# A change to a kernel

A Trainium2 kernel in Tile for eight cores. Each change is traced through the code before it is run; then its result is given, and at the end why.

## The inputs

From the reference program:

~~~python
D_MODEL = 2048
BATCH = 1
SEQ = 256
DEPTH = 2
N_MIXERS = 2
N_HEADS = 16
HEAD_DIM = D_MODEL // N_HEADS
DSA_KV_HEADS = 4
DSA_GROUP = N_HEADS // DSA_KV_HEADS
IDX_HEADS = 16
IDX_DIM = 128
TOPK_MAX = 256
Q_BLOCK = 128
D_FF = 5632
CONV_WIDTH = 3
ROPE_THETA = 10000.0
NORM_EPS = 1e-6
N_A_LAYERS = (DEPTH + 1) // 2
N_B_LAYERS = DEPTH // 2
DSA_Q_COLS = N_HEADS * HEAD_DIM
DSA_KV_COLS = DSA_KV_HEADS * HEAD_DIM
DSA_QI_COLS = IDX_HEADS * IDX_DIM
DSA_KI_COLS = IDX_DIM
DSA_WI_COLS = IDX_HEADS
DSA_IN_COLS = DSA_Q_COLS + 2 * DSA_KV_COLS + DSA_QI_COLS + DSA_KI_COLS + DSA_WI_COLS
kernel_name = "hybrid_stickbreaking_dsa_convffn"
_drawn_inputs = setup_float32
def setup_float32(seed: int = 0) -> dict:
    key = jax.random.key(0)
    ks = jax.random.split(key, 16)
    f32 = jnp.float32
    def nrm(k, shape, fan_in):
        return jax.random.normal(k, shape, f32) * (fan_in ** -0.5)
    def gain(k, shape):
        return 1.0 + 0.02 * jax.random.normal(k, shape, f32)
    return {
        "x": jax.random.normal(ks[0], (BATCH, SEQ, D_MODEL), f32),
        "attn_norm_g": gain(ks[1], (DEPTH, D_MODEL)),
        "ffn_norm_g": gain(ks[2], (DEPTH, D_MODEL)),
        "sb_w_qkv": nrm(ks[3], (N_A_LAYERS, D_MODEL, 3 * N_HEADS * HEAD_DIM), D_MODEL),
        "sb_w_o": nrm(ks[4], (N_A_LAYERS, N_HEADS * HEAD_DIM, D_MODEL), N_HEADS * HEAD_DIM),
        "dsa_w_in": nrm(ks[5], (N_B_LAYERS, D_MODEL, DSA_IN_COLS), D_MODEL),
        "dsa_q_norm_g": gain(ks[6], (N_B_LAYERS, HEAD_DIM)),
        "dsa_k_norm_g": gain(ks[7], (N_B_LAYERS, HEAD_DIM)),
        "dsa_ik_norm_g": gain(ks[8], (N_B_LAYERS, IDX_DIM)),
        "dsa_w_o": nrm(ks[9], (N_B_LAYERS, N_HEADS * HEAD_DIM, D_MODEL), N_HEADS * HEAD_DIM),
        "ffn_w_up": nrm(ks[10], (DEPTH, D_MODEL, 2 * D_FF), D_MODEL),
        "ffn_conv_w": nrm(ks[11], (DEPTH, CONV_WIDTH, 2 * D_FF), CONV_WIDTH),
        "ffn_conv_b": 0.01 * jax.random.normal(ks[12], (DEPTH, 2 * D_FF), f32),
        "ffn_w_down": nrm(ks[13], (DEPTH, D_FF, D_MODEL), D_FF),
    }
def setup_float32(seed=0):
    import zlib
    import numpy as np
    out = dict(_drawn_inputs(seed))
    spreads = {}
    factors = {'dsa_q_norm_g': 8.0, 'dsa_k_norm_g': 8.0, 'dsa_ik_norm_g': 3.512, 'ffn_conv_b': 3.808}
    for name, (base, spread) in spreads.items():
        noise = np.random.default_rng([zlib.crc32(name.encode()), seed]).standard_normal(out[name].shape)
        drawn = base * np.exp(spread * noise) if base else spread * noise
        out[name] = __import__('jax').numpy.asarray(drawn.astype(out[name].dtype))
    for name, factor in factors.items():
        out[name] = (out[name] * factor).astype(out[name].dtype)
    return out
def setup_inputs():
    return {k: jnp.asarray(v).astype(jnp.bfloat16) for k, v in setup_float32(0).items()}
~~~

## The kernel

This version passes the check below. Parts that the changes do not touch are left out, as marked.

~~~python
import math
import numpy as np
import concourse.bass as bass
from concourse import mybir
F32 = mybir.dt.float32
BF = mybir.dt.bfloat16
FP = mybir.dt.float16
ALU = mybir.AluOpType
ACT = mybir.ActivationFunctionType
AX = mybir.AxisListType
G = [list(range(8))]
AGB = 4
K1 = 5
EPS = 1e-6
NEG = -1.0e30
SC = 1.0 / math.sqrt(128.0)
def input_shard_spec():
    eight = ("core_a", "core_b", "hbm")
    return {
        "sb_w_o": (None, None, eight),
        "dsa_w_o": (None, None, eight),
        "ffn_w_down": (None, None, eight),
    }
# ... lines 24 to 37 left out
def kernel(tc, ins, outs):
# ... lines 39 to 46 left out
    with es:
# ... lines 48 to 52 left out
        def bank(name):
            return pp.tile([128, 512], F32, name=name, tag="mm", bufs=5)
        def small(name, dt=F32):
            return pp.tile([128, 2048 // mybir.dt.size(dt)], dt, name=name, tag="sm", bufs=3)
        wz = ap_.tile([128, 128], BF, name="wz", tag="dg", bufs=2)
        nc.gpsimd.memset(wz[:], 0.0)
        wps = bank("warm")
        def warm(n):
            for _ in range(n):
                nc.tensor.matmul(wps[:, 0:128], wz[:], wz[:], start=True, stop=True)
        warm(24)
        x_d = ins["x"][0]
        xt = [ap_.tile([128, 2048], BF, name=f"xt{t}", tag="four", bufs=2) for t in range(2)]
        gst = cp.tile([25, 128], BF, name="gst")
        cst = cp.tile([128, 8 * 128 + 256], F32, name="cst")
        idb = cp.tile([128, 128], BF, name="idb")
        wqkv_d = ins["sb_w_qkv"][0]
        wbig = wp.tile([128, 16, 768], BF, name="wqkv", tag="win", bufs=1)
        def lqkv(j, eng, k0=0, k1=16):
            eng.dma_start(
                out=wbig[:, k0:k1, j * 256 : (j + 1) * 256],
                in_=wqkv_d[k0 * 128 : k1 * 128, bass.ds(pid * 256 + j * 2048, 256)].rearrange("(k p) c -> p k c", p=128),
            )
# ... lines 76 to 87 left out
        xo_t = ap_.tile([128, 2, 256], BF, name="xo_t", tag="k1", bufs=K1)
        nc.sync.dma_start(out=xo_t[:], in_=x_d[:, bass.ds(pid * 256, 256)].rearrange("(b p) f -> p b f", p=128))
        def load_wo(name, eng):
            w = wp.tile([128, 16, 256], BF, name=name, tag="wo", bufs=1)
            eng.dma_start(out=w[:], in_=ins[name][0].rearrange("(k p) c -> p k c", p=128))
            return w
# ... lines 94 to 100 left out
        cstg = ap_.tile([11, 8, 128], BF, name="cstg", tag="t2", bufs=4)
# ... lines 102 to 121 left out
        def load_up(l):
            w = wp.tile([128, 16, 1408], BF, name=f"up{l}", tag="up", bufs=1)
            u_d = ins["ffn_w_up"][l]
            eng, p_ = (nc.scalar, pida) if l == 0 else (nc.sync, pid)
            def part(d0, half, c0, n, k0=0, k1=16):
                off = p_ * 704 + half * 5632 + c0
                eng.dma_start(
                    out=w[:, k0:k1, d0 : d0 + n],
                    in_=u_d[k0 * 128 : k1 * 128, bass.ds(off, n)].rearrange("(k p) c -> p k c", p=128),
                )
            def chunk(c, half):
                if half == 0:
                    part(c * 352, 0, c * 352, 352)
                elif c == 0:
                    part(768, 1, 0, 352)
                else:
                    part(1120, 1, 352, 288)
                    part(704, 1, 640, 64)
# ... lines 140 to 153 left out
        def gate_on(eng, cell, fn):
            (eng.copy if eng is nc.scalar else eng.tensor_copy)(cell, epst[0:1, :])
            fn()
        def load_down(l):
            eng = nc.scalar if l == 0 else nc.sync
            d = ins["ffn_w_down"][l].rearrange("(r q) c -> r q c", q=704)
            w = wp.tile([128, 8, 5, 256], BF, name=f"dn{l}", tag="dn", bufs=1)
            m = wp.tile([128, 8, 256], BF, name=f"dnm{l}", tag="dnm", bufs=1)
            def chunk(c):
                if c < 4:
                    for r in (2 * c, 2 * c + 1):
                        eng.dma_start(out=w[:, r], in_=d[r, 0:640, :].rearrange("(i p) c -> p i c", p=128))
                else:
                    for u in range(2):
                        eng.dma_start(out=m[u * 64 : u * 64 + 64], in_=d[:, 640:704, :].rearrange("r p c -> p r c"))
# ... lines 169 to 177 left out
        epst = cp.tile([128, 1], F32, name="epst")
        nc.gpsimd.memset(epst[:], EPS)
        mine = cp.tile([128, 8], F32, name="mine")
        nc.sync.dma_start(out=mine[:], in_=own_d[bass.ds(pid, 1), :].to_broadcast([128, 8]))
        lneps = cp.tile([128, 1], F32, name="lneps")
        nc.gpsimd.memset(lneps[:], math.log(EPS))
        idh = cp.tile([128, 128], FP, name="idh")
        gp = cp.tile([128, 25], F32, name="gp")
# ... lines 186 to 188 left out
        def at(shape, dt, name, tag, bufs):
            return ap_.tile(shape, dt, name=name, tag=tag, bufs=bufs)
        turn = [0]
        def stream():
            turn[0] += 1
            return turn[0] % 3
        def exchange(dst, src, prep, ns=4200):
            with tc.collective(replica_groups=G, shared_outs=[dst], sems=1, stream=stream()) as cc:
                (recv,) = cc.sems
                prep()
                inc = cc.remote_dma_broadcast_einops(dst, src, remote_sem=recv, repeat="R p f -> S p R f")
                cc.wait_inc(recv, inc, acquire=[dst], expected_ns=ns)
        class Several:
            def __init__(self, dsts):
                self.dsts, self.n, self.inc = dsts, 0, 0
            def __enter__(self):
                self.cm = tc.collective(replica_groups=G, shared_outs=self.dsts, sems=len(self.dsts), stream=stream())
                self.cc = self.cm.__enter__()
                return self
            def __exit__(self, *a):
                return self.cm.__exit__(*a)
            def send(self, src, ns=3500, part=None, last=True):
                dst, sem = self.dsts[self.n], self.cc.sems[self.n]
                self.inc += self.cc.remote_dma_broadcast_einops(
                    dst if part is None else part, src, remote_sem=sem, repeat="R p f -> S p R f"
                )
                if last:
                    self.cc.wait_inc(sem, self.inc, acquire=[dst], expected_ns=ns)
                    self.n, self.inc = self.n + 1, 0
        def mms(ps, pairs, start=True, stop=True):
            n = len(pairs)
            for i, (l, r) in enumerate(pairs):
                nc.tensor.matmul(ps, l, r, start=start and i == 0, stop=stop and i == n - 1)
        def split(dst_hi, dst_lo, src):
            nc.scalar.copy(dst_hi, src)
            nc.vector.tensor_tensor(dst_lo, src, dst_hi, ALU.subtract)
        def rstd_diag(rs, name, act=False):
            dg = at([128, 128], F32, f"dg_{name}", "dg", 2)
            if act:
                nc.scalar.activation(dg[:], ident, ACT.Copy, scale=rs)
            else:
                nc.vector.tensor_scalar(dg[:], ident, rs, None, ALU.mult)
            return dg
        def bcast_rstd(rs, name, act=False, dg=None):
            if dg is None:
                dg = rstd_diag(rs, name, act)
            ps = small(f"bcp_{name}")
            nc.tensor.matmul(ps[:, 0:128], ones, dg[:], start=True, stop=True)
            bc = at([128, 128], F32, f"bc_{name}", "bc", 3)
            (nc.scalar.copy if act else nc.vector.tensor_copy)(bc[:], ps[:, 0:128])
            return bc
        def rstd_col(ss, name):
            rs = at([128, 1], F32, f"rs_{name}", "rs", 4)
            nc.scalar.activation(rs[:], ss, ACT.Ln, bias=epst[:], scale=1.0 / 2048.0)
            nc.scalar.activation(rs[:], rs[:], ACT.Exp, scale=-0.5)
            return rs
        def go(g, n=1):
            for _ in range(n):
                next(g)
        def fin(g):
            for _ in g:
                pass
# ... lines 251 to 254 left out
        def enter_t(tb, q):
            if (tb, q) == (0, 3):
                ps = pp.tile([128, 1024], BF, name="xtp03", tag="mm", bufs=5)
            else:
                ps = small(f"xtp{tb}{q}", BF)
            xps[tb, q] = ps
            for i in range(4):
                k = q * 4 + i
                nc.tensor.transpose(ps[:, i * 128 : (i + 1) * 128], xt[tb][:, k * 128 : (k + 1) * 128], idb[:])
        def enter_e(tb, q):
            if h0[tb] is None:
                h0[tb] = at([128, 2, 16, 128], FP, f"h0_{tb}", "ag", AGB)
            h, ps = h0[tb], xps.pop((tb, q))
            for i in range(4):
                k = q * 4 + i
                nc.scalar.activation(h[:, 0, k, :], ps[:, i * 128 : (i + 1) * 128], ACT.Copy, scale=gp[:, k : k + 1])
            for i in range(4):
                k = q * 4 + i
                nc.vector.scalar_tensor_tensor(
                    h[:, 1, k, :], ps[:, i * 128 : (i + 1) * 128], gp[:, k : k + 1], h[:, 0, k, :], ALU.mult, ALU.subtract
                )
        def enter_s(tb):
            ss = at([128, 1], F32, f"ss0_{tb}", "ss", 2)
            junk = at([128, 2048], BF, f"junk{tb}", "ag", AGB)
            nc.scalar.activation(junk[:], xt[tb][:], ACT.Square, accum_out=ss[:])
            rc0[tb] = rstd_col(ss[:], f"l0{tb}")
        def enter_bc(tb):
            bc0[tb] = bcast_rstd(rc0[tb][:], f"l0{tb}")
        gsw = cp.tile([128, 3], F32, name="gsw")
        tabc = cp.tile([128, 2, 2, 2, 128], FP, name="tabc")
        tabi = cp.tile([128, 2, 2, 128], F32, name="tabi")
        cvp = cp.tile([128, 8, 12], F32, name="cvp")
# ... lines 287 to 343 left out
        def v0(tb):
            h = h0[tb]
            psv = bank(f"vps{tb}")
            mms(psv[:, 0:256], [(h[:, pr, k, :], wbig[:, k, 512:768]) for pr, k in rhs0])
            v = at([128, 2, 256], FP, f"v{tb}", "v0", 2)
            nc.scalar.activation(v[:, 0, :], psv[:, 0:256], ACT.Copy, scale=rc0[tb][:])
            nc.vector.scalar_tensor_tensor(v[:, 1, :], psv[:, 0:256], rc0[tb][:], v[:, 0, :], ALU.mult, ALU.subtract)
            vv[tb] = v
        O = [None, None]
        def attn0(tb):
            nst = tb + 1
            W = nst * 128
            def t2(name):
                return at([128, 2, 256], F32, f"{name}{tb}", "t2", 4)
# ... lines 358 to 408 left out
        def wo(tb, w, npr, name):
            ps = [bank(f"wo_{name}{f}") for f in range(2)]
            for f in range(2):
                mms(
                    ps[f][:, 0:128],
                    [(w[:, k, f * 128 : f * 128 + 128], O[tb](k, pr)) for k in range(16) for pr in range(npr)],
                )
            return [p[:, 0:128] for p in ps]
        def wo_half(tb, w, name, f, parts):
            ps = bank(f"wo_{name}{f}")
            mms(ps[:, 0:128], [(w[:, k, f * 128 : f * 128 + 128], O[tb](k, 0)) for k in range(16)])
            parts.append(ps[:, 0:128])
        def send_x2(parts, gcol, tb, name, pair, mid0, mid1=None):
# ... lines 422 to 453 left out
            def acc(k, pr):
                f = k % 2
                o = (k // 2) * (n + 2 * f) + pr * 128
                return e16[f][:, o : o + 128]
            R = {"acc": acc, "two": True}
            def recv():
                ss = at([128, 1], F32, f"ss_{name}", "ss", 2)
                s8 = at([128, 8], F32, f"s8_{name}", "m8", 2)
                nc.scalar.activation(s8[:], evs[1][:, :, n // 2], ACT.Copy, accum_out=ss[:])
                R["rs"] = rstd_col(ss[:], name)
                R["dg"] = rstd_diag(R["rs"][:], name, True)
            def recv_bc():
                R["bc"] = bcast_rstd(R["rs"][:], name, True, R["dg"])
            R["recv"], R["recv_bc"] = recv, recv_bc
            return R
        def send_x(parts, gcol, tb, name, pair, mid=None, act=False):
# ... lines 470 to 493 left out
            def acc(k, pr):
                o = (k // 2) * st_ + pr * 256 + (k % 2) * 128
                return e16[:, o : o + 128]
            R = {"acc": acc}
            def recv():
                ss = at([128, 1], F32, f"ss_{name}", "ss", 2)
                if act:
                    s8 = at([128, 8], F32, f"s8_{name}", "m8", 2)
                    nc.scalar.activation(s8[:], ev[:, :, nf // 2], ACT.Copy, accum_out=ss[:])
                else:
                    nc.vector.tensor_reduce(ss[:], ev[:, :, nf // 2], AX.X, ALU.add)
                R["rs"] = rstd_col(ss[:], name)
            def recv_bc():
                R["bc"] = bcast_rstd(R["rs"][:], name, act)
            R["recv"], R["recv_bc"] = recv, recv_bc
            return R
        halos = [cp.tile([128, 11, 2], F32, name="halo0")]
        halo1 = cp.tile([128, 11, 2], FP, name="halo1")
        HB = {0: 0, 1: 1, 5: 2, 6: 3, 2: 4, 3: 5, 7: 6, 8: 7, 10: 8, 4: 9, 9: 10}
        ncb = cp.tile([128, 11], F32, name="ncb")
        PIECES = [((0, 1), (5, 2), (3, 4)), ((0, 1), (2, 3), (5, 4))]
# ... lines 515 to 520 left out
            def lhs(k, j):
                if j == 10:
                    return ws[:, k, 640:768]
                o = (j // 5) * 768 + (j % 5) * 128
                return ws[:, k, o : o + 128]
            def slot(i):
                if i == 5 or i == 2:
                    return 1, int(i == 2)
                return (0 if i < 2 else 2), (i in (1, 4)) * npr
            def piece(i):
                pi, s0 = slot(i)
                if pi not in src:
                    src[pi] = at([128, 4, 128], FP, f"pc{l}{tb}{pi}", "pc", 2)
                return src[pi], s0
            def at_unit(q, fn):
                later.setdefault(q, []).append(fn)
# ... lines 537 to 554 left out
            def stage2(q, j, ut, c, w):
                nc.vector.scalar_tensor_tensor(c[:], ut[:, 1:129], w(1), c[:], ALU.mult, ALU.add)
                nc.vector.scalar_tensor_tensor(c[:], ut[:, 0:128], w(0), c[:], ALU.mult, ALU.add)
                if j < 5:
                    gate(j, c[:], 128)
                elif j < 10:
                    glu(q, j - 5, cv[j][:], 128)
                else:
                    gate(5, c[0:64, :], 64)
                    vs = at([64, 128], F32, f"vs{l}{tb}", "lo", 1)
                    nc.scalar.copy(vs[:], c[64:128, :])
                    at_unit(q + 2, lambda: glu(q + 1, 5, vs[:], 64))
            def gate(i, g, np_):
                s = at([128, 128], F32, f"s{l}{tb}{i}", "sl", 3)
                se = s[0:np_, :]
                nc.scalar.activation(se, g, ACT.Exp, scale=-1.0)
                nc.scalar.activation(se, se, ACT.Ln, bias=1.0)
                nc.scalar.activation(se, se, ACT.Exp, scale=-1.0)
                sg[i] = (s, g)
            def glu(q, i, v, np_):
                s, g = sg.pop(i)
                se = s[0:np_, :]
                p, s0 = piece(i)
                nc.vector.tensor_tensor(se, se, g, ALU.mult)
                if npr == 1 and np_ == 128:
                    nc.vector.tensor_tensor(p[:, s0, :], se, v, ALU.mult)
                else:
                    nc.vector.tensor_tensor(se, se, v, ALU.mult)
                    nc.scalar.copy(p[0:np_, s0, :], se)
                    at_unit(q + 2, lambda: low_part(i, s, p, s0, np_))
                if i in (1, 2):
                    at_unit(q + 2, lambda: gather(i - 1, lambda: None))
            def low_part(i, s, p, s0, np_):
                if np_ == 128:
                    nc.vector.tensor_tensor(p[:, s0 + 1, :], s[:], p[:, s0, :], ALU.subtract)
                else:
                    nc.vector.tensor_tensor(s[0:64, :], s[0:64, :], p[0:64, s0, :], ALU.subtract)
                    nc.scalar.copy(p[64:128, s0, :], s[0:64, :])
            def gather(pi, prep):
                n = 2 * npr if pi != 1 else npr + 1
                t = piece(PIECES[l][pi][0])[0]
                ev = at([128, 8, n, 128], FP, f"pv{l}{tb}{pi}", "ag", AGB)
                exchange(ev[:].rearrange("p r s t -> p r (s t)"), t[:, 0:n, :].rearrange("p s t -> p (s t)"), prep)
                res.append((ev, n))
            def vec(q):
                if q == 0:
                    R["recv"]()
                    R["recv_bc"]()
                stage1(q, q >= 9)
                for fn in later.pop(q, []):
                    fn()
                if q >= 9:
                    for fn in later.pop(q + 1, []):
                        fn()
            for q, j in enumerate(order):
                pso = bank(f"up{l}{tb}{q}")[:, 0:128]
                psb[j] = pso
                mms(pso, [(lhs(k, j), acc(k, pr)) for k in range(16) for pr in range(npr)])
                if q < 10:
                    vec(q)
                    yield
            def prep():
                vec(10)
                for q in range(11, 15):
                    for fn in later.pop(q, []):
                        fn()
            gather(2, prep)
            yield
        dgw = cp.tile([128, 11, 3, 128], FP, name="dgw")
        def diag(j):
            for x in range(3):
                nc.scalar.activation(dgw[:, j, x, :], ident, ACT.Copy, scale=cvp[:, 3 + x, j : j + 1])
        class Up1:
            def __init__(self, tb, R, ws, res):
                self.tb, self.R, self.ws, self.res = tb, R, ws, res
                self.src = {}
            def slot(self, i):
                pi = 0 if i < 2 else (1 if i < 4 else 2)
                if pi not in self.src:
                    self.src[pi] = at([128, 2, 128], FP, f"pd{self.tb}{pi}", "pc" if pi < 2 else "pd", 2 if pi < 2 else 1)
                return self.src[pi], ({5: 0, 4: 1}[i] if pi == 2 else i % 2)
            def mm(self, Gs, split=False):
                banks = [bank(f"up1{self.tb}{G[0]}") for G in Gs]
                self.mm_to(Gs, banks, split)
                return banks
            def mm_to(self, Gs, banks, split=False, only=None):
                acc, ws = self.R["acc"], self.ws
                steps = [range(0, 16, 2), range(1, 16, 2)] if split else [range(16)]
                for u, ks in enumerate(steps):
                    for G, ps in zip(Gs, banks):
                        for n, j in enumerate(G):
                            if only is not None and n not in only:
                                continue
                            o = 640 if j == 10 else (j // 5) * 768 + (j % 5) * 128
                            mms(
                                ps[:, n * 128 : n * 128 + 128],
                                [(ws[:, k, o : o + 128], acc(k, 0)) for k in ks],
                                u == 0 and (n == 0 or not split),
                                u == len(steps) - 1 and (n == len(G) - 1 or not split),
                            )
            def ev(self, G, ps):
                n, tb = len(G), self.tb
                ut = at([128, 4, 130], FP, f"ug{tb}{G[0]}", "ug", 4)
                bc = bc3(self.R["bc"][:], n)
                nc.vector.tensor_tensor(
                    ut[:, 0:n, 2:130], ps[:, 0 : n * 128].rearrange("p (a b) -> p a b", a=n), bc, ALU.mult
                )
                st = HB[G[1]] - HB[G[0]] if n > 1 else 1
                h = halo1[:, HB[G[0]] : HB[G[0]] + (n - 1) * st + 1 : st, :]
                if tb == 0:
                    nc.vector.memset(ut[:, 0:n, 0:2], 0.0)
                    nc.vector.tensor_copy(h, ut[:, 0:n, 128:130])
                else:
                    nc.vector.tensor_copy(ut[:, 0:n, 0:2], h)
                return ut
            def cv(self, G, ut):
                if self.tb == 0:
                    cs = []
                    for n, j in enumerate(G):
                        c = at([128, 128], F32, f"c1{self.tb}{j}", "cv", 4)
                        nc.scalar.activation(c[:], ut[:, n, 2:130], ACT.Copy, scale=cvp[:, 5, j : j + 1])
                        cs.append(c)
                    for n, j in enumerate(G):
                        for x in range(2):
                            nc.vector.scalar_tensor_tensor(
                                cs[n][:], ut[:, n, x : x + 128], cvp[:, 3 + x, j : j + 1], cs[n][:], ALU.mult, ALU.add
                            )
                    return lambda n, p0=0, p1=128: cs[n][p0:p1, :]
                c = small(f"cv1{self.tb}{G[0]}")
                for n, j in enumerate(G):
                    mms(c[:, n * 128 : n * 128 + 128], [(dgw[:, j, x, :], ut[:, n, x : x + 128]) for x in range(3)])
                return lambda n, p0=0, p1=128: c[p0:p1, n * 128 : n * 128 + 128]
            def gate(self, G, c):
                ng = sum(1 for j in G if j < 5 or j == 10)
                if ng == 0:
                    return
                s = at([128, 2, 128], F32, f"sg{self.tb}{G[0]}", "t2", 4)
                m = 64 if G[0] == 10 and ng == 1 else 128
                for n in range(ng):
                    j = G[n]
                    mj = 64 if j == 10 else 128
                    nc.scalar.activation(s[0:mj, n, :], c(n, 0, mj), ACT.Exp, bias=ncb[0:mj, j : j + 1], scale=-1.0)
                    if mj == 64 and ng > 1:
                        nc.scalar.copy(s[64:128, n, :], ident[64:128, :])
                nc.scalar.activation(s[0:m, 0:ng, :], s[0:m, 0:ng, :], ACT.Ln, bias=1.0)
                nc.scalar.activation(s[0:m, 0:ng, :], s[0:m, 0:ng, :], ACT.Exp, scale=-1.0)
                return s
            def gate2(self, G, c, s, sg):
                ng = sum(1 for j in G if j < 5 or j == 10)
                for n in range(ng):
                    j = G[n]
                    mj = 64 if j == 10 else 128
                    nc.vector.scalar_tensor_tensor(
                        s[0:mj, n, :], c(n, 0, mj), cvp[0:mj, 7, j : j + 1], s[0:mj, n, :], ALU.add, ALU.mult
                    )
                    sg[5 if j == 10 else j] = s[0:mj, n, :]
                    if j == 10:
                        vs = at([64, 128], F32, f"vs1{self.tb}", "lo", 1)
                        nc.scalar.activation(vs[:], c(n, 64, 128), ACT.Identity, bias=cvp[64:128, 7, 10:11])
                        p, s0 = self.slot(5)
                        nc.vector.tensor_tensor(p[0:64, s0, :], s[0:64, n, :], vs[:], ALU.mult)
                        nc.vector.memset(p[64:128, s0, :], 0.0)
            def val(self, G, c, sg):
                for n, j in enumerate(G):
                    if 5 <= j < 10:
                        p, s0 = self.slot(j - 5)
                        nc.vector.scalar_tensor_tensor(
                            p[:, s0, :], c(n), cvp[:, 7, j : j + 1], sg.pop(j - 5), ALU.add, ALU.mult
                        )
            def gather(self, pi, prep):
                prep()
                ev = tail_ev[self.tb * 3 + pi]
                tail.send(self.src[pi][:].rearrange("p s t -> p (s t)"), 3000)
                self.res.append((ev, 2))
        tail = tail_ev = None
        def up1_packed(U):
            groups = [[0, 1, 5, 6], [2, 3, 7, 8], [10, 4, 9]]
            ps = []
            for n, G in enumerate(groups[:2]):
                ps.append(U.mm([G])[0])
                if n == 0:
                    U.R["recv"]()
                    U.R["recv_bc"]()
                yield
            ps.append(bank(f"up1{U.tb}g2"))
            U.mm_to(groups[2:], ps[2:], only=(0,))
            yield
            U.mm_to(groups[2:], ps[2:], only=(1, 2))
            yield
            uts = [U.ev(G, p) for G, p in zip(groups[:2], ps)]
            cs = [U.cv(groups[0], uts[0])]
            yield
            uts.append(U.ev(groups[2], ps[2]))
            ss = [U.gate(groups[0], cs[0])]
            yield
            for pi, G in enumerate(groups):
                U.slot(PIECES[1][pi][0])
                if pi > 0:
                    cs.append(U.cv(G, uts[pi]))
                    ss.append(U.gate(G, cs[pi]))
                def prep():
                    sg = {}
                    U.gate2(G, cs[pi], ss[pi], sg)
                    U.val(G, cs[pi], sg)
                U.gather(pi, prep)
                if pi > 0:
                    yield
        def up1_stream(U):
            groups = [[10], [0, 5], [1, 6], [2, 7], [3, 8], [4], [9]]
            send = {2: 0, 4: 1, 6: 2}
            sg, ps, us, cs, ss = {}, {}, {}, {}, {}
            def ev(n):
                us[n] = U.ev(groups[n], ps[n])
            def cv(n):
                cs[n] = U.cv(groups[n], us[n])
                ss[n] = U.gate(groups[n], cs[n])
            def back(n):
                U.gate2(groups[n], cs[n], ss[n], sg)
                U.val(groups[n], cs[n], sg)
                if n in send:
                    U.gather(send[n], lambda: None)
            def mm(n):
                ps[n] = U.mm([groups[n]])[0]
            ps[0], ps[1] = U.mm(groups[:2], True)
            U.R["recv"]()
            U.R["recv_bc"]()
            yield
            mm(2)
            ev(0)
            ev(1)
            cv(0)
            yield
            cv(1)
            mm(3)
            ev(2)
            back(0)
            yield
            cv(2)
            back(1)
            yield
            mm(4)
            ev(3)
            cv(3)
            back(2)
            mm(5)
            ev(4)
            cv(4)
            back(3)
            mm(6)
            ev(5)
            cv(5)
            back(4)
            ev(6)
            yield
            cv(6)
            back(5)
            back(6)
            yield
        def wslots(l, pi, r, npr):
            w, m = DN[l]
            out_ = []
            sl = 0
            for i in PIECES[l][pi]:
                if i == 5:
                    out_.append((sl, m[:, r, :]))
                    sl += 1
                else:
                    for pr in range(npr):
                        out_.append((sl, w[:, r, i, :]))
                        sl += 1
            return out_
        def down0(tb, res, parts):
            ps = [bank(f"dn{tb}{f}") for f in range(2)]
            for pi in range(3):
                ev, n = res[pi]
                for f in range(2):
                    mms(
                        ps[f][:, 0:128],
                        [
                            (w[:, f * 128 : f * 128 + 128], ev[:, r, s, :])
                            for r in range(8)
                            for s, w in wslots(0, pi, r, 2)
                        ],
                        start=pi == 0,
                        stop=pi == 2,
                    )
                    if pi == 2:
                        parts.append(ps[f][:, 0:128])
                        yield
                if pi < 2:
                    yield
        qi, ki, wic = [None, None], [None, None], [None, None]
        q1, k1, v1 = [[None, None], [None, None]], [None, None], [None, None]
        def swap_rope(ps, tb, slot, name):
            sw = at([128, 128], F32, f"sw_{name}", "r5", 4)
            nc.scalar.copy(sw[0:64, :], ps[64:128, :])
            nc.scalar.copy(sw[64:128, :], ps[0:64, :])
            t1 = at([128, 128], F32, f"t1_{name}", "r5", 4)
            if slot is None:
                ct_, st_ = cosT[:, tb * 128 : tb * 128 + 128], sinT[:, tb * 128 : tb * 128 + 128]
            else:
                ct_, st_ = tabi[:, tb, 0, :], tabi[:, tb, 1, :]
            nc.vector.tensor_tensor(t1[:], ps, ct_, ALU.mult)
            nc.vector.tensor_tensor(sw[:], sw[:], st_, ALU.mult)
            nc.vector.tensor_tensor(t1[:], t1[:], sw[:], ALU.add)
            return t1
        def head_sq(ps, name):
            sq = at([128, 128], F32, f"hsq_{name}", "r5", 4)
            nc.scalar.activation(sq[:], ps, ACT.Square)
            return sq
        def head_ss(sq, n):
            sp_ = small("hss")
            nc.tensor.matmul(sp_[:, 0 : n * 128], ones, sq, start=True, stop=True)
            return sp_
        def head_rms(sp_, n, R, r):
            e2 = R["e2"][:] if n == 1 else bc3(R["e2"][:], n)
            sp3 = sp_[:, 0 : n * 128]
            if n > 1:
                sp3 = sp3.rearrange("p (a b) -> p a b", a=n)
            nc.vector.scalar_tensor_tensor(r, sp3, 1.0 / 128.0, e2, ALU.mult, ALU.add)
            nc.scalar.activation(r, r, ACT.Ln)
            nc.scalar.activation(r, r, ACT.Exp, scale=-0.5)
            return r
        kp2 = [(k, pr) for k in range(16) for pr in range(2)]
        def idx(tb, R, pay_out):
            acc = R["acc"]
            nst = tb + 1
            W = nst * 128
            sets = [kp2]
            if "two" in R:
                sets = [[(k, pr) for k, pr in kp2 if k % 2 == f] for f in range(2)]
            ns_ = len(sets)
            psw = small(f"wi{tb}")
            ps = bank(f"ip{tb}")
            pk = ps[:, 0:128]
            pq = [None, None]
            def wi_part(u):
                mms(psw[:, 0:16], [(acc(k, pr), win[:, k, 384:400]) for k, pr in sets[u]], start=u == 0, stop=u == ns_ - 1)
            def ki_pairs(u):
                return [(win[:, k, 256:384], acc(k, pr)) for k, pr in sets[u]]
            def qi_part(hh, u):
                if u == 0:
                    pq[hh] = bank(f"iq{tb}{hh}")[:, 0:128]
                mms(
                    pq[hh],
                    [(win[:, k, hh * 128 : hh * 128 + 128], acc(k, pr)) for k, pr in sets[u]],
                    start=u == 0,
                    stop=u == ns_ - 1,
                )
            if ns_ == 2:
                wi_part(0)
                mms(pk, ki_pairs(0), stop=False)
                qi_part(0, 0)
                yield
                qi_part(1, 0)
                yield
            u = ns_ - 1
            wi_part(u)
            R["recv"]()
            yield
            wc = at([128, 2], F32, f"wic{tb}", "wi", 2)
            wm = at([128, 2, 8], F32, f"wim{tb}", "wim", 2)
            nc.vector.tensor_tensor(wm[:], psw[:, 0:16].rearrange("p (r h) -> p h r", h=2), mine[:].unsqueeze(1).to_broadcast([128, 2, 8]), ALU.mult)
            nc.vector.tensor_reduce(wc[:], wm[:], AX.X, ALU.add)
            kis = ki_pairs(u)
            two = "two" in R
            def bc_e2(when):
                if when == 0:
                    R["recv_bc"]()
                else:
                    e2 = at([128, 128], F32, f"e2_{tb}", "b2", 2)
                    nc.scalar.activation(e2[:], R["bc"][:], ACT.Ln)
                    nc.scalar.activation(e2[:], e2[:], ACT.Exp, bias=lneps[:], scale=-2.0)
                    R["e2"] = e2
            cutp = len(kis) - 12
            mms(pk, kis[:cutp], start=u == 0, stop=False)
            if two:
                bc_e2(0)
            mms(pk, kis[cutp:], start=False)
            if two:
                bc_e2(1)
            sq = head_sq(pk, f"i{tb}")
            rr = swap_rope(pk, tb, 2, f"i{tb}")
            yield
            t = at([128, 2, 2, 128], FP, f"qi{tb}", "qk", 4)
            kt = at([128, 2, 128], FP, f"ki{tb}", "ki", 2)
            ki[tb] = kt
            r = at([128, 2, 256], F32, f"rl{tb}", "t2", 4)
            def q_out(hh):
                rq = swap_rope(pq[hh], tb, None, f"q{tb}{hh}")
                split(t[:, 0, hh, :], t[:, 1, hh, :], rq[:])
            qi_part(0, u)
            hs = head_ss(sq[:], 1)
            if not two:
                bc_e2(0)
            q_out(0)
            if not two:
                bc_e2(1)
            yield
            hr = head_rms(hs, 1, R, at([128, 128], F32, f"hr_i{tb}", "r5", 4)[:])
            nc.vector.tensor_tensor(rr[:], rr[:], hr, ALU.mult)
            split(kt[:, 0, :], kt[:, 1, :], rr[:])
            qi_part(1, u)
            q_out(1)
            yield
            def score(hh):
                lg = bank(f"lg{tb}{hh}")
                for st in range(nst):
                    o = st * 128
                    mms(lg[:, o : o + 128], [(t[:, a, hh, :], ki[st][:, b, :]) for a, b in P3])
                return lg
# ... lines 966 to 983 left out
        SB = [None, None]
        def topk(tb, ev):
            W = (tb + 1) * 128
# ... lines 987 to 1009 left out
        def vproj1(tb, R):
            ps = bank(f"v1p{tb}")
            mms(ps[:, 0:128], [(R["acc"](k, 0), win[:, k, 400:528]) for k in range(16)])
            v = at([128, 128], FP, f"v1_{tb}", "v1", 2)
            nc.scalar.activation(v[:], ps[:, 0:128], ACT.Copy, scale=R["rs"][:])
            v1[tb] = v
# ... lines 1016 to 1043 left out
        def attn1(tb):
            nst = tb + 1
            W = nst * 128
# ... lines 1047 to 1079 left out
            def prep():
                for hh in range(2):
                    o = hh * 128
                    mms(op[:, o : o + 128], [(v1[st][:], pt[:, hh, st * 128 : st * 128 + 128]) for st in range(nst)])
                nc.scalar.copy(pay[:], op[:, 0:256])
            exchange(ev[:], pay[:], prep, 3500)
            O[tb] = lambda k, pr: ev[:, k // 2, (k % 2) * 128 : (k % 2) * 128 + 128]
            yield
        def down1(tb, res):
            nh = tb + 1
            n = 256 // nh
            ps = [bank(f"fd{tb}{h}") for h in range(nh)]
            for pi in range(3):
                ev, _ = res[pi]
                for h in range(nh):
                    mms(
                        ps[h][:, 0:n],
                        [(ev[:, r, s, :], w[:, h * n : h * n + n]) for r in range(8) for s, w in wslots(1, pi, r, 1)],
                        start=pi == 0,
                        stop=pi == 2,
                    )
                    if pi == 0:
                        for f in range(h * 2 // nh, (h + 1) * 2 // nh):
                            o = f * 128 - h * n
                            nc.tensor.matmul(ps[h][:, o : o + 128], xown[tb][:, f, :], ident, start=False, stop=False)
                yield
            yo = at([128, 256], BF, f"yo{tb}", "yo", 2)
            for h in range(nh):
                (nc.scalar.copy if h == 0 else nc.vector.tensor_copy)(yo[:, h * n : h * n + n], ps[h][:, 0:n])
                tail.send(yo[:, h * n : h * n + n], 3000, ya_ev[tb][:, :, h * n : h * n + n], h == nh - 1)
            nc.sync.dma_start(out=out[0, tb * 128 : (tb + 1) * 128, :].rearrange("p (r f) -> p r f", r=8), in_=ya_ev[tb])
            yield
        DN = [None, None]
        for q in range(4):
            enter_t(0, q)
        warm(8)
        for q in range(4):
            enter_e(0, q)
        enter_s(0)
        enter_s(1)
        qk0(0, 0)
        qk0(0, 1)
        A, B = attn0(0), attn0(1)
        for q in range(3):
            enter_t(1, q)
        go(A)
        for q in range(3):
            enter_e(1, q)
        up0, lu0 = load_up(0)
        DN[0], ld0 = load_down(0)
        lu0[0]()
        v0(0)
        enter_t(1, 3)
        enter_e(1, 3)
        go(A)
        qk0(1, 0)
        go(A)
        qk0(1, 1)
        lu0[1]()
        params()
        go(B)
        pw = wo(0, wo0, 2, "l00")
        RA = send_x(pw, 18, 0, "f00", True, mid=lambda: go(B))
        v0(1)
        lu0[2]()
        go(B)
        wi_d = ins["dsa_w_in"][0]
        win = wp.tile([128, 16, 912], BF, name="win1", tag="win", bufs=1)
        kva = nc.scalar.snap(pida // 2)
        def lwin(dst0, n, off):
            nc.scalar.dma_start(out=win[:, :, dst0 : dst0 + n], in_=wi_d[:, bass.ds(off, n)].rearrange("(k p) c -> p k c", p=128))
        def lki():
            nc.scalar.dma_start(out=win[:, :, 256:400], in_=wi_d[:, 5120:5264].rearrange("(k p) c -> p k c", p=128))
        lw = [
            lki,
            lambda: lwin(0, 256, pida * 256 + 3072),
            lambda: lwin(400, 128, kva * 128 + 2560),
            lambda: lwin(784, 128, kva * 128 + 2048),
            lambda: lwin(528, 256, pida * 256),
        ]
        resA, resB = [], []
        UA = ffn_up(0, 0, RA, up0, 2, resA)
        go(UA, 2)
        lu0[3]()
        go(UA, 2)
        ld0[0]()
        pw = wo(1, wo0, 2, "l01")
        RB = send_x(pw, 18, 1, "f01", True, mid=lambda: go(UA))
        ld0[1]()
        for c in range(2, 5):
            ld0[c]()
            go(UA)
        go(UA)
        fin(UA)
        UB = ffn_up(0, 1, RB, up0, 2, resB)
        pA, pB = [], []
        DA = down0(0, resA, pA)
        go(DA)
        go(UB)
        for j in range(3):
            diag(j)
        go(DA)
        lw[0]()
        for j in range(3, 5):
            diag(j)
        fin(DA)
        XA = send_x(pA, 16, 0, "a10", True, mid=lambda: go(UB))
        lw[1]()
        go(UB)
        diag(5)
        go(UB)
        lw[2]()
        diag(6)
        go(UB)
        lw[3]()
        diag(7)
        go(UB)
        evA, evB = [], []
        IA = idx(0, XA, evA)
        go(IA)
        diag(8)
        go(UB)
        go(IA)
        lw[4]()
        go(IA)
        wo1 = load_wo("dsa_w_o", nc.scalar)
        diag(9)
        go(UB)
        go(IA)
        diag(10)
        go(UB)
        go(UB)
        go(IA, 2)
        fin(UB)
        up1, lu1 = load_up(1)
        DB = down0(1, resB, pB)
        go(DB)
        TA = topk(0, evA[0])
        go(TA)
        gate_on(nc.vector, up1[0:1, 0, 0:1], lu1[0])
        fin(TA)
        go(DB)
        vproj1(0, XA)
        QA = qkproj1(0, XA)
        go(QA, 4)
        go(DB)
        DN[1], ld1 = load_down(1)
        XB = send_x2(pB, 16, 1, "a11", True, lambda: go(DB), lambda: go(QA))
        gate_on(nc.scalar, up1[0:1, 8, 768:769], lu1[1])
        fin(QA)
        S = attn1(0)
        IB = idx(1, XB, evB)
        go(IB)
        go(S)
        go(IB, 2)
        go(S)
        go(IB)
        go(S)
        go(IB)
        go(S)
        gate_on(nc.scalar, up1[0:1, 0, 1120:1121], lu1[2])
        go(IB)
        QB = qkproj1(1, XB)
        go(QB)
        go(IB)
        go(QB)
        go(IB)
        pw = []
        wo_half(0, wo1, "l10", 0, pw)
        R1 = send_x2(pw, 20, 0, "f10", False, lambda: wo_half(0, wo1, "l10", 1, pw))
        TB = topk(1, evB[0])
        go(TB, 3)
        go(QB, 2)
        vproj1(1, XB)
        gate_on(nc.scalar, up1[0:1, 8, 1120:1121], lambda: (lu1[3](), [f() for f in ld1]))
        go(QB)
        go(TB)
        go(QB)
        SBn = attn1(1)
        go(TB)
        fin(QB)
        go(TB)
        res1A, res1B = [], []
        V1 = up1_packed(Up1(0, R1, up1, res1A))
        go(V1)
        go(SBn)
        fin(TB)
        go(V1)
        go(SBn)
        go(V1)
        go(SBn, 2)
        go(V1, 2)
        pw2 = []
        wo_half(1, wo1, "l11", 0, pw2)
        R2 = send_x2(pw2, 20, 1, "f11", False, lambda: wo_half(1, wo1, "l11", 1, pw2))
        tbuf = [at([128, 2, 8, 2, 128], FP, f"pv1{i}", "ag", AGB) for i in range(3)]
        tail_ev = [tbuf[i // 2][:, i % 2] for i in range(6)]
        yb = at([128, 2, 8, 256], BF, "yab", "ag", AGB)
        ya_ev = [yb[:, i] for i in range(2)]
        tail = Several([e.rearrange("p r s t -> p r (s t)") for e in tail_ev] + ya_ev)
        with tail:
            go(V1)
            D1 = down1(0, res1A)
            V2 = up1_stream(Up1(1, R2, up1, res1B))
            go(V2)
            go(V1)
            go(V2)
            fin(V1)
            go(D1)
            go(V2, 2)
            go(D1)
            go(V2)
            go(D1)
            fin(V2)
            fin(D1)
            fin(down1(1, res1B))
~~~

## The check

Each version is built for the chip and then run in the instruction-level simulator with its race detector on. The run must end, and the outputs must be finite and agree with the reference within bounds. A version can fail by a data race, a semaphore race, a deadlock, NaN or inf, wrong values, a read of memory that it has not written, or a refusal by the build. The simulator fills memory that was never written with NaN and refuses most reads of bytes that still belong to an earlier tile. Tile gives a tile its slot at its first write; tiles of one tag take their slots in the order in which the code first writes them, while other ready work may be reordered; a deadlock over slots is found when the kernel is built.

## Change 1, to the kernel above

~~~diff
--- before.py
+++ after.py
@@ -757,8 +757,7 @@
                     U.gate2(G, cs[pi], ss[pi], sg)
                     U.val(G, cs[pi], sg)
                 U.gather(pi, prep)
-                if pi > 0:
-                    yield
+                yield
         def up1_stream(U):
             groups = [[10], [0, 5], [1, 6], [2, 7], [3, 8], [4], [9]]
             send = {2: 0, 4: 1, 6: 2}
@@ -1278,12 +1277,11 @@
         ya_ev = [yb[:, i] for i in range(2)]
         tail = Several([e.rearrange("p r s t -> p r (s t)") for e in tail_ev] + ya_ev)
         with tail:
-            go(V1)
+            go(V1, 2)
             D1 = down1(0, res1A)
             V2 = up1_stream(Up1(1, R2, up1, res1B))
-            go(V2)
+            go(V2, 2)
             go(V1)
-            go(V2)
             fin(V1)
             go(D1)
             go(V2, 2)
~~~

### Trace

1. Hunk by hunk.
 - `up1_packed`: the loop's `yield` loses `if pi > 0:`, so the generator now pauses after the pi=0 gather too. It touches `ss`, `cs`, `pc`/`pd` pieces and the `tail.send` timing.
 - Driver: `go(V1)` becomes `go(V1, 2)`, the first `go(V2)` becomes `go(V2, 2)`, and the second `go(V2)` is dropped. This moves V2's second segment (`mm(2)`, `ev(0)`, `ev(1)`, `cv(0)`) in front of V1's pieces 1 and 2. Tags concerned: `mm` 5, `sm` 3, `ug` 4, `cv` 4, `t2` 4, `pc` 2, `pd` 1, `lo` 1; also `halo1` and `tail`'s semaphores.

2. Generator counts. V1 yields twice in the first loop, twice around the two `mm_to` calls, once after `cs`, once after `ss`: six. The loop now adds three, so nine in all. Before `with tail`, `go(V1)` three times plus `go(V1, 2)` consumes five. Inside: `go(V1, 2)` reaches yields 6 and 7, `go(V1)` yield 8, and `fin(V1)` yield 9 and the end. V2 has six yields: `go(V2, 2)` takes two, then 2, 1, `fin`, the same total as before. No `next` meets an exhausted generator.

3. Segment order. Old: V1[6], V2[1], V1[pi0, pi1], V2[2], V1[pi2]. New: V1[6, pi0], V2[1], V2[2], V1[pi1], V1[pi2]. Does pi0 send before `tail` exists? `tail = Several(...)` and `with tail:` precede `go(V1, 2)`, and only yield 7 calls `U.gather(0, ...)`. `pi` in `prep` is read at once, since `gather` calls `prep()` on its first line.

4. Semaphores. `send` takes `self.dsts[self.n], self.cc.sems[self.n]` by call order, while results are read from `tail_ev[self.tb * 3 + pi]`. New call order: V1 pi0 gets n=0, pi1 n=1, pi2 n=2. V2's first send is in `back(2)`, in its fifth segment, after `fin(V1)`: n=3, then 4 and 5. D1's `yo` send comes in `fin(D1)`, after `fin(V2)`: n=6; the last is n=7. Index and destination agree for all eight.

5. Halos. V2's `ev(0)` does `nc.vector.tensor_copy(ut[:, 0:n, 0:2], h)` and is now earlier than V1's last pieces. Are its columns written? V1's `ev` for groups 0 and 1 ran before yield 5, and for `[10, 4, 9]` before yield 6. Group `[10]` reads HB 8, written by that third group; `[0, 5]` reads columns 0 and 2, written by the first group's 0..3. Every halo write precedes in code and Tile carries the dependency.

6. Tag `ug`, four slots. V1 makes uts0, uts1, uts2; V2 makes two more in its second segment while uts1 and uts2 are still unread by `U.cv`. Is the fifth stuck? uts0's last reader is `U.cv(groups[0], uts[0])`, before yield 5, and V1's copy of it to `halo1` is done by then too. Live set: uts1, uts2 and V2's two, exactly four. V2's `ev(2)` makes the next one in segment 3, after `go(V1)` has read uts1, `fin(V1)` has read uts2 and V2's own `cv(0)` has read its first. No wait here depends on a later `ug` tile.

7. Tag `t2`. ss0 is last used in pi0 (`gate2`, then `val` pops it). V2's `[10]` gate tile is live from its `cv(0)` to `back(0)`; ss1 and ss2 are made and consumed meanwhile. At most two or three are live out of four.

8. Tag `cv`: four tiles from group 0, released by pi0; four for group 1 in pi1; three for group 2 in pi2. V2 has tb=1 and takes `small(...)` instead, so the interleaving does not reach this tag.

9. PSUM. V1's banks were evacuated by `U.ev` before yields 5 and 6. Order in `mm` is unchanged: V2's two, `mm(2)`, then D1's one. In `sm`, the broadcast tile then `cv1` for `[10]`, with no V1 use between them; also unchanged.

10. `pc`, `pd`, `lo`. V1 writes pc0, pc1, then pd and `vs10`; V2 first touches `pd` and `lo` in `back(0)`, segment 3, after `fin(V1)`. First-write order is the same as before. `down1(0, res1A)` is first advanced after `fin(V1)`, so all three `res` entries exist.

11. Operands: no instruction, shape or engine is new, so legality and space do not move. The bodies of `send_x2` and `attn1` are partly left out; their call order is untouched.

12. Weighing. The tightest new point is V2's second `ug` tile filling the fourth live slot; `cs = [U.cv(groups[0], uts[0])]` frees the slot it needs. Send order, halos and tags all close. The change is a reordering with dependencies intact, and the forecast is that it passes.

Verdict before the run: it passes the check (chance of passing: 92 in 100).

### Result

The version passed the check.

## Why change 1 passed

A near version deadlocked:

~~~text
concourse.bass_interp.DeadlockException: Deadlock detected!
Tile pd02_3806 (needed by I-3828, InstTensorTensor from kernel.py::715) is waiting for a slot of tag 'pd' of pool 'ap' (bufs=1); all of that tag's slots are held by pd12_3803.
If the tiles on a line above must be live at the same time, raise bufs= for their tag or give some of them another tag.
Core 0, ins I-3829, InstMemset from kernel.py::716 deadlocked waiting for instruction I-3828, InstTensorTensor from kernel.py::715 to start in instruction I-3829
Core 0, ins I-3830, InstTensorScalarPtr from kernel.py::707 deadlocked waiting for instruction I-3829, InstMemset from kernel.py::716 to start in instruction I-3830
[cut]
~~~

From that version to this one:

~~~diff
--- before.py
+++ after.py
@@ -1283,8 +1283,7 @@
             go(V2, 2)
             go(V1)
+            fin(V1)
             go(D1)
-            go(V2)
-            fin(V1)
-            go(V2)
+            go(V2, 2)
             go(D1)
             go(V2)
~~~

The easiest place to break is tag `pd`, which has one slot. In `slot`, `pi == 2` takes a tile from it with bufs 1, so `pd02` (V1) and `pd12` (V2) share that slot. Tile gives the slot at the first write, in code order.

V1 first writes `pd02` in its last piece, inside `fin(V1)`, at `p[0:64, s0, :], s[0:64, n, :], vs[:]` in `gate2`. V2 first writes `pd12` by the same line in `back(0)`, its third segment. Here `fin(V1)` stands straight after `go(V1)` and before the `go(V2, 2)` that enters that segment. So `pd02` is written and its send issued first.

The near version ran `go(D1)` and `go(V2)` before `fin(V1)`. `pd12` was written first and held the slot. The message names this pair: `pd02_3806` waits, held by `pd12_3803`. `pd12` is needed until the send inside `back(6)`, in V2's last segment, whose code follows V1's last piece. Likely V2's later writes of `pd12` stand behind the blocked V1 ones; the rest of the message is cut. I-3829 and I-3830 are the `gate2` memset and product queued behind I-3828.

The slot rule is stated with the check, and the message confirms it.

On a chip. No chip run of this version is shown, and a pass in the simulator leaves that open.

The trace in hindsight. Step 10 decided it: V2 first touches `pd` "in `back(0)`, segment 3, after `fin(V1)`", exactly the order the near version broke. One false step: step 1 says the segment is moved "in front of V1's pieces 1 and 2". It already ran ahead of piece 2; only piece 1 is newly passed, as step 3's own listing shows. Recounted and right: nine V1 yields, six V2 yields, send indices 0 to 7, four live `ug` tiles. Step 12 put the weight on `ug`, but the near version's failure was at `pd`, which has a single slot. The pass settles, for the simulator, the `ug`, `t2` and halo doubts. No step guessed at left-out lines; step 11 names two.

To carry over. When interleaved generators are reordered, list for each tag with bufs=1 which generator writes it first and where its last reader stands; the first tile's last use must not depend on the other generator's first write, or stand behind it where the order is fixed, as under `manual_schedule`.
